# A change to a kernel

A Trainium2 kernel in raw Bass. Each change is traced through the code before it is run; then its result is given, and at the end why.

## The inputs

From the reference program:

~~~python
D_MODEL = 1024
BATCH = 1
SEQ = 512
DEPTH = 1
DEC_BATCH = 1
DEC_SEQ = 1024
PAST_LEN = 128
HEAD_DIM = 64
N_HEADS = D_MODEL // HEAD_DIM
A_HEADS = N_HEADS // 2
A_KV_HEADS = 2
A_GROUP = A_HEADS // A_KV_HEADS
A_RADIUS = 128
B_HEADS = N_HEADS - A_HEADS
B_DILATIONS = ((128, 1), (512, 4), (2048, 16))
A_WIDTH = A_HEADS * HEAD_DIM
A_KV_WIDTH = A_KV_HEADS * HEAD_DIM
B_WIDTH = B_HEADS * HEAD_DIM
MIX_WIDTH = A_WIDTH + B_WIDTH
IN_WIDTH = A_WIDTH + 2 * A_KV_WIDTH + 3 * B_WIDTH
N_EXPERTS = 16
N_GROUPS = 4
EXPERTS_PER_GROUP = N_EXPERTS // N_GROUPS
TOP_K = 2
D_EXPERT = 256
D_SHARED = 256
DEEPNORM_ALPHA = (2 * DEPTH) ** 0.25
DEEPNORM_BETA = (8 * DEPTH) ** -0.25
LN_EPS = 1e-5
RMS_EPS = 1e-6
kernel_name = "hybrid_bidir_window_dilated_moe_encoder"
_drawn_inputs = setup_inputs
def setup_inputs(seed: int = 0) -> dict:
    key = jax.random.key(seed)
    ks = jax.random.split(key, 22)
    nrm = jax.random.normal
    f32 = jnp.float32
    col_scale = jnp.concatenate([
        jnp.ones((A_WIDTH + A_KV_WIDTH,), f32),
        jnp.full((A_KV_WIDTH,), DEEPNORM_BETA, f32),
        jnp.ones((2 * B_WIDTH,), f32),
        jnp.full((B_WIDTH,), DEEPNORM_BETA, f32)])
    return {
        "x_prompt": nrm(ks[0], (BATCH, SEQ, D_MODEL), f32),
        "x_sample": nrm(ks[1], (DEC_BATCH, DEC_SEQ, D_MODEL), f32),
        "w_in": nrm(ks[2], (DEPTH, D_MODEL, IN_WIDTH), f32) * D_MODEL ** -0.5 * col_scale,
        "sink_a": nrm(ks[3], (DEPTH, A_HEADS), f32),
        "norm_a": 1.0 + 0.02 * nrm(ks[4], (DEPTH, A_WIDTH), f32),
        "norm_b": 1.0 + 0.02 * nrm(ks[5], (DEPTH, B_WIDTH), f32),
        "w_out": nrm(ks[6], (DEPTH, MIX_WIDTH, D_MODEL), f32) * MIX_WIDTH ** -0.5 * DEEPNORM_BETA,
        "ln1_g": 1.0 + 0.02 * nrm(ks[7], (DEPTH, D_MODEL), f32),
        "ln1_b": 0.02 * nrm(ks[8], (DEPTH, D_MODEL), f32),
        "w_router": nrm(ks[9], (D_MODEL, N_EXPERTS), f32) * D_MODEL ** -0.5,
        "router_bias": 0.01 * nrm(ks[10], (N_EXPERTS,), f32),
        "w_gate": nrm(ks[11], (DEPTH, N_EXPERTS, D_MODEL, D_EXPERT), f32) * D_MODEL ** -0.5,
        "w_up": nrm(ks[12], (DEPTH, N_EXPERTS, D_MODEL, D_EXPERT), f32) * D_MODEL ** -0.5,
        "w_down": nrm(ks[13], (DEPTH, N_EXPERTS, D_EXPERT, D_MODEL), f32) * D_EXPERT ** -0.5 * DEEPNORM_BETA,
        "ws_gate": nrm(ks[14], (DEPTH, D_MODEL, D_SHARED), f32) * D_MODEL ** -0.5,
        "ws_up": nrm(ks[15], (DEPTH, D_MODEL, D_SHARED), f32) * D_MODEL ** -0.5,
        "ws_down": nrm(ks[16], (DEPTH, D_SHARED, D_MODEL), f32) * D_SHARED ** -0.5 * DEEPNORM_BETA,
        "ln2_g": 1.0 + 0.02 * nrm(ks[17], (DEPTH, D_MODEL), f32),
        "ln2_b": 0.02 * nrm(ks[18], (DEPTH, D_MODEL), f32),
    }
def setup_inputs(seed=0):
    import zlib
    import numpy as np
    out = dict(_drawn_inputs(seed))
    spreads = {}
    factors = {}
    for name, (base, spread) in spreads.items():
        noise = np.random.default_rng([zlib.crc32(name.encode()), seed]).standard_normal(out[name].shape)
        drawn = base * np.exp(spread * noise) if base else spread * noise
        out[name] = __import__('jax').numpy.asarray(drawn.astype(out[name].dtype))
    for name, factor in factors.items():
        out[name] = (out[name] * factor).astype(out[name].dtype)
    return out
~~~

## The kernel

This version passes the check below. Parts that the changes do not touch are left out, as marked.

~~~python
import numpy as np
import concourse.bass as bass
from concourse import mybir
from contextlib import ExitStack
FP32 = mybir.dt.float32
FP32R = mybir.dt.float32r
I32 = mybir.dt.int32
U32 = mybir.dt.uint32
ALU = mybir.AluOpType
ACT = mybir.ActivationFunctionType
AX = mybir.AxisListType
P = 128
D = 1024
# ... lines 14 to 30 left out
LATE = TOKENS // ST - EARLY
# ... lines 32 to 35 left out
UNITS = 72
BLOCK = 8
GT = 512
PRE = 6
GROUPS = 9
LAST_GROUPS = 6
WO_UNITS = (36, 37, 38, 39, 40, 41, 42, 43, 50, 51, 52, 53, 54, 55, 56, 57)
MERGES = (46, 57, 62)
OT_UNIT = 55
OP_UNIT = 58
OP_UNITS = 12
OT0 = 10752
BIG = 3.0e38
def constants():
    h = np.arange(1, 17, dtype=np.float32)
    slopes = np.exp2(-8.0 * h / 16).astype(np.float32)
    p = np.arange(P)[:, None]
    hd8 = np.float32(8.0)
    def table(step, ok, slope, mult=None):
        t = -slope * np.abs(step).astype(np.float32)
        if mult is not None:
# ... lines 57 to 68 left out
    row = np.zeros((P, 512), np.float32)
# ... lines 70 to 77 left out
def encoder_layer(nc, x, w_in, sink, norm_a, norm_b, w_out, ln1_g, ln1_b, w_router, router_bias,
# ... lines 79 to 86 left out
    with ctx:
        def isb(name, *shape):
            return ctx.enter_context(nc.sbuf_tensor(name, list(shape), I32))
        def cut(tensor):
            at = [0]
            def take(*dims):
                n = int(np.prod(dims))
                v = tensor[:, at[0]:at[0] + n]
                at[0] += n
                assert at[0] <= tensor.shape[1], (tensor.name, at[0])
                if len(dims) == 2:
                    v = v.rearrange("p (a b) -> p a b", b=dims[1])
                if len(dims) == 3:
                    v = v.rearrange("p (a b c) -> p a b c", b=dims[1], c=dims[2])
                return v
# ... lines 102 to 105 left out
        take, _ = cut(keep)
        cst = take(512)
        ident, tri, iota_p = cst[:, 0:128], cst[:, 128:256], cst[:, 256:384]
# ... lines 109 to 136 left out
        def plain(a):
            return a.bitcast(FP32)
        RAW = 2 * D + KD * D
        with ExitStack() as phase:
# ... lines 141 to 169 left out
            t2 = take(2, 384)
            b_work = phase.enter_context(nc.sbuf_tensor("b_work", [P, 7088], FP32))
# ... lines 172 to 178 stand in the diff
        with ExitStack() as phase:
            raw_o_t = phase.enter_context(nc.sbuf_tensor("raw_o", [P, KD * D], FP32))
# ... lines 181 to 185 left out
            with ExitStack() as part:
                part.enter_context(nc.sbuf_tensor("oT0_space", [P, OT0], FP32))
                oT0_hi, oT0_lo = split_pair(part, "oT0", D)
# ... lines 189 to 209 left out
            oT_hi, oT_lo = split_pair(phase, "oT", 2 * D)
            def om_of(t, s):
                return x1T_flat if isinstance(t, int) and t == 1 else om[s]
        GU = KD * 2 * DE
        with ExitStack() as phase:
            phase.enter_context(nc.sbuf_tensor("xg2_space", [P, RAW + 8 * D], FP32))
            xg2 = split_pair(phase, "xgT2", KD * 2 * P)
        d_work = ctx.enter_context(nc.sbuf_tensor("d_work", [P, RAW + TILES * D], FP32))
        take, _ = cut(d_work)
# ... lines 219 to 257 left out
        take, move = cut(d_work)
# ... lines 259 to 265 left out
        bank = [ctx.enter_context(nc.psum_tensor(f"bank{b}", [P, 512], FP32)) for b in range(8)]
        names = """id_loaded c_loaded x_ld0 x_ld1 xt_made xts_ready
            v_made v_ready vb_st0 vb_st1 proj_made proj_hi proj_ready dup_done dup_q ta_loaded t1_loaded t2_loaded
            v1_loaded v2_loaded qk_made biased exp_done pT_made pT_ready pv_made o_ready q_placed steps_begun steps_late zeros_ready y_zeroed
            o_st0 o_st1 o_st2 wo_loaded wr_loaded ln1_loaded
            wv_ld0 wv_ld1 wv_ld2 wv_ld3 wv_ld4 wv_ld5 wv_ld6 wv_ld7 wv_hi wv_made xs_hi wraw_ld wq_hi wq_lo wo_hi wo_lo
            od_ld0 od_ld1 xr_ld0 xr_ld1 x1_st0 x1_st1 op_made res_done oT_made oT_hi oT_lo om_ready
            merge_need merge_exp merged squares rms_rstd ln_var ln_rstd x1_ready x1T_made x1T_ready
            lg_made lg_ready lgexp_done
            rows_ld rows1_ld base_ld acc_st acc_copied wg_ld wd_ld wg_hi wg_lo wd_hi wd_lo xgT_made xg_hi xg_lo gx_made sg_ready
            hx_made h_hi h_lo dx_made y_read0 y_read1 y_st0 y_st1
            cum_need cum_made cum_read ej_ready id_need idm_made table_ready ids_col dst_col gathers_begun stores_begun g_ld late_ld
            gcol_ready ln2_loaded z_var z_eps z_rstd fin_ready out_st0 out_st1""".split()
        names += [f"acc_ld{t}" for t in range(TILES)]
        S = {n: ctx.enter_context(nc.semaphore(n)) for n in names}
# ... lines 281 to 294 left out
        for g in range(3):
# ... lines 296 to 316 left out
            for half in range(2):
                hp = slice(HD * half, HD * half + HD)
                ks = KB[:, half, s0:s0 + L].rearrange("c (g r s) -> c r g s", r=4, s=P)
                for r in range(4):
                    off = P * (1 - b)
                    q = [(Q[(3 + g) % 2][:, 0] if half else Q4)[:, part, P * r:P * r + P] for part in range(2)]
                    kinds.append((2, half, q[0], q[1], [(L // 4, ks[:, r])], L // 4, t2[:, half, off:off + L // 4],
# ... lines 324 to 330 stand in the diff
                return stage_part, sums
            return stage_part.rearrange("p (r s) -> p r s", r=4), sums.rearrange("p (s r) -> p r s", r=4)
        FIRST = [("k", 0), ("k", 1), ("k", 2), ("q", 0), ("q", 1), ("k", 0)]
        def proj_plan(ranges):
            plan = {}
            for n, (a, b) in enumerate(ranges):
# ... lines 337 to 350 stand in the diff
            return (u - UNITS, i + 1, False) if not last else None
        LATE0 = EARLY + 6
# ... lines 353 to 360 left out
        def _(sp):
# ... lines 362 to 368 left out
            def wait(sem, value):
                sp.wait_ge(S[sem], value)
                if not isinstance(value, int):
                    sp.sem_inc(S["steps_begun"], 1)
            sp.dma_start(xin[:, 0, :], x_t[0]).then_inc(x_ld[0], 16)
            sp.dma_start(ident, const[:, 0:P]).then_inc(S["id_loaded"], 16)
# ... lines 375 to 382 left out
            def load_qa(i, m):
                wait("wq_lo", 2 * m)
                load_w(QA0 + i * HD, QA0 + 256 + i * HD)
            def load_qb(i, m):
                wait("wq_lo", 2 * m)
                load_w(QB0 + i * P, QB0 + HD + i * P)
            def load_kb(i, m):
                wait("wq_lo", 2 * m)
# ... lines 391 to 418 left out
            def dup(n, what, g, slot, keys):
                wait("proj_ready", n + 1)
                cols = slice(GT * g, GT * g + GT)
                for half in range(2):
                    rows = slice(HD * half, HD * half + HD)
                    for part in range(2):
                        src = plain(stage[part][rows, :])
                        if what == "k":
                            sp.dma_start(plain(keys[HD * part:HD * part + HD, half, cols]), src)\
                              .then_inc(S["dup_done"], 16)
                        else:
                            for other in range(2):
                                sp.dma_start(plain(Q[slot][HD * other:HD * other + HD, half, part, :]), src)\
                                  .then_inc(S["dup_q"], 16)
# ... lines 433 to 463 left out
            for n in range(PRE - 1):
# ... lines 465 to 467 left out
            def store_o(b, i):
                kind, g = BLOCKS[b]
                wait("o_ready", i * 18 + 2 * b + 2)
# ... lines 471 to 473 left out
            def dup_pair(n, i):
                what, g, slot = PROJ[n]
                dup(PRE + GROUPS * i + n, what, g, slot, KB)
# ... lines 477 to 479 left out
            def pair(i, last):
                if i == 0:
                    dup(PRE - 1, "k", 0, None, KB)
                else:
                    wait("qk_made", i * UNITS + 1)
                    dup(GROUPS * i + (PRE - 1), "q", 1, 1, None)
                load_v1(i)
                load_v2(i)
                wait("qk_made", i * UNITS + 8)
                dup_pair(0, i)
# ... lines 490 to 501 stand in the diff
                    sp.dma_start(raw_o[:, 4:8, :], w_out[512:1024].rearrange("(k p) n -> p k n", p=P))\
                      .then_inc(S["wo_loaded"], 16)
                store_o(2, i)
                if not last:
                    wait("biased", i * UNITS + 24)
                    sp.dma_start(tA, tab_a[i + 1]).then_inc(S["ta_loaded"], 16)
# ... lines 508 to 515 stand in the diff
                    sp.dma_start(odt[0], od_t[0]).then_inc(od_ld[0], 16)
                    dup_pair(5, i)
                else:
                    dup_pair(4, i)
                    store_o(3, i)
                    wait("qk_made", i * UNITS + 36)
                    load_qa(i + 1, 3 * i + 5)
                    wait("qk_made", i * UNITS + 40)
                    dup_pair(5, i)
                    store_o(4, i)
                store_o(5, i)
                if last:
                    sp.wait_ge(S["dup_q"], 128 * 6 * PAIRS)
                    sp.dma_start(odt[1], od_t[1]).then_inc(od_ld[1], 16)
                    sp.wait_ge(S["merged"], 1)
                    sp.dma_start(odt[0], od_t[2]).then_inc(od_ld[0], 16)
                if not last:
                    dup_pair(6, i)
                store_o(6, i)
                if not last:
                    wait("qk_made", i * UNITS + 56)
                    dup_pair(7, i)
                store_o(7, i)
                if not last:
                    wait("qk_made", i * UNITS + 68)
                    load_qb(i + 1, 3 * i + 6)
                    wait("biased", i * UNITS + 72)
                    sp.dma_start(t1, tab_1[i + 1]).then_inc(S["t1_loaded"], 16)
                    sp.dma_start(t2, tab_2[i + 1]).then_inc(S["t2_loaded"], 16)
                if last:
                    sp.wait_ge(S["merged"], 2)
                    sp.dma_start(odt[1], od_t[3]).then_inc(od_ld[1], 16)
                if last:
                    wait("qk_made", i * UNITS + 68)
# ... lines 550 to 555 left out
            wait("o_ready", 18 * PAIRS)
            sp.wait_ge(S["pT_ready"], UNITS * PAIRS)
# ... lines 558 to 564 left out
            def c_step(t, s, ok):
                if ok(2) and not (isinstance(t, int) and t < 2):
                    sp.wait_ge(S["merged"], t + 1)
# ... lines 568 to 622 left out
            wait("wg_lo", (more * 2 + 5) * KD)
            load_raw_gu(ws_gate, ws_up)
            def load_late(n):
                wait("xgT_made", (more * 2 + (EARLY + 4 + n)) * 2)
# ... lines 627 to 632 left out
            wait("wd_lo", more * 8 + 20)
# ... lines 634 to 636 left out
            wait("wg_lo", (more * 2 + 6) * KD)
            sp.dma_start(ln2g, ln2_g.partition_broadcast(P)).then_inc(S["ln2_loaded"], 16)
            sp.dma_start(ln2b, ln2_b.partition_broadcast(P)).then_inc(S["ln2_loaded"], 16)
            for half in range(2):
                wait("y_st0" if half == 0 else "y_st1", more * 32 + 64)
# ... lines 642 to 651 left out
        def _(pe):
            def transposes(src, banks, sem):
# ... lines 654 to 656 left out
                last.then_inc(sem, 1)
# ... lines 658 to 693 left out
            def proj(w, g, k, b):
                last = three(bank[b][:], w[0][:, k * P:k * P + P], w[1][:, k * P:k * P + P],
                             xT[:, g, 0, k, :], xT[:, g, 1, k, :], k == 0, k == KD - 1)
                if k == KD - 1:
                    last.then_inc(S["proj_made"], 1)
            pe.wait_ge(S["xts_ready"], TILES)
            pe.wait_ge(S["v_ready"], TILES)
            for n in range(PRE):
                what, g = FIRST[n]
                if n in (0, 3, 5):
                    pe.wait_ge(S["wq_lo"], (2, 0, 0, 4, 0, 6)[n])
                if n >= 2:
                    pe.wait_ge(S["proj_ready"], n - 1)
# ... lines 707 to 710 left out
            def qk(u, i, last):
                kind, half, q_hi, q_lo, k, n, tab, v = kinds[u]
                if u in KEYS:
                    first, per = KEYS[u]
                    pe.wait_ge(S["dup_done"], 64 * (first + (i * 3 if u else 0)))
                if u in QUERIES:
                    first, per = QUERIES[u]
                    pe.wait_ge(S["dup_q"], 128 * (first + i * 6))
                if kind == 2 and u % 4 == 0:
# ... lines 720 to 726 stand in the diff
                        o = o.rearrange("p (g s) -> p g s", s=P)
                    nc.tensor.matmul(o, q_hi, keys, start=True, stop=False)
                    end = nc.tensor.matmul(o, q_lo, keys, start=False, stop=True)
                    at += c
                end.then_inc(S["qk_made"], 1)
            def pT(u, i, last):
                kind, half, q_hi, q_lo, k, n, tab, v = kinds[u]
                pe.wait_ge(S["exp_done"], i * UNITS + u + 1)
                at = [sum(r for r, _ in v[:c]) for c in range(len(v))]
# ... lines 736 to 742 stand in the diff
                if u == 24:
                    pe.wait_ge(S["v1_loaded"], (i + 1) * 96)
                if u == 32:
                    pe.wait_ge(S["v2_loaded"], (i + 1) * 48)
                pe.wait_ge(S["pT_ready"], i * UNITS + u + 1)
                o = bank[4 + (u // 4) % 2][:, HD * (u % 4):HD * (u % 4) + HD]
                for c, (r, rows) in enumerate(v):
                    end = nc.tensor.matmul(o, probT[0:r, u % 2, P * c:P * c + P], rows,
                                           start=c == 0, stop=c == len(v) - 1)
                if u % 4 == 3:
                    end.then_inc(S["pv_made"], 1)
            def proj_steps(g, i, last):
# ... lines 755 to 762 stand in the diff
                pe.wait_ge(S["om_ready"], t + 1)
                if t > 2:
                    pe.wait_ge(S["oT_lo"], t)
                transposes(om_of(t, s), banks, S["oT_made"])
            def op_first(n):
                k, c = n % KD, n // KD
                if n == 0:
                    pe.wait_ge(S["oT_lo"], 1)
                if c == 0:
                    pe.wait_ge(S["wo_lo"], 2 * k + 2)
                last = three(bank[6 + c][:], oT0_hi[:, k * P:k * P + P], oT0_lo[:, k * P:k * P + P],
                             w_o[:, k, 0, 512 * c:512 * c + 512], w_o[:, k, 1, 512 * c:512 * c + 512],
                             k == 0, k == KD - 1)
                if n == 2 * KD - 1:
# ... lines 777 to 783 stand in the diff
                        pe.wait_ge(S["proj_ready"], PRE + GROUPS * i + LAST_GROUPS)
                        ot(0, 0, bank[6:8])
                    if last and OP_UNIT <= g < OP_UNIT + OP_UNITS:
                        op_first(g - OP_UNIT)
                    if (at := unit_at(g + 1, i, last)) is not None:
                        pT(*at)
                    pv(g, i)
# ... lines 791 to 796 left out
            pe.wait_ge(S["pT_ready"], UNITS * PAIRS)
            pe.wait_ge(S["wr_loaded"], 64)
            def dxt(src, half, q, n):
# ... lines 800 to 813 left out
                else:
                    pe.wait_ge(S["oT_lo"], TILES)
# ... lines 816 to 818 left out
            def op(t, s, first=False, between=None):
                pe.wait_ge(S["oT_lo"], t + 1)
# ... lines 821 to 823 left out
                if between is not None:
                    order.sort(key=lambda kc: kc[1])
                for k, c in order:
                    if between is not None and (k, c) == (0, 1):
                        between()
                    a, b = s * D + k * P, 512 * c
                    last = three(bank[c][:], oT_hi[:, a:a + P], oT_lo[:, a:a + P],
                                 w_o[:, k, 0, b:b + 512], w_o[:, k, 1, b:b + 512], k == 0, k == KD - 1)
                last.then_inc(S["op_made"], 1)
            def x1t(t, s, first=False, banks=bank[2:4]):
                pe.wait_ge(S["x1_ready"], t + 1)
                if not first:
                    pe.wait_ge(S["x1T_ready"], t)
                transposes(x1s[:, s, :], banks, S["x1T_made"])
            def rt(t, first=False):
                pe.wait_ge(S["x1T_ready"], t + 1)
# ... lines 840 to 976 left out
            end = more * 2 + (EARLY + 4 + LATE - 1)
            for half in range(2):
                ddn(end, LATE % 2, half, LATE0 + LATE - 1)
        @block.scalar
        def _(act):
            def copy(o, i):
                return nc.scalar.activation(o, i, ACT.Copy)
            def two_banks(dst, banks, sem):
                copy(dst[:, 0:4, :], banks[0][:].rearrange("p (k c) -> p k c", c=P))
                copy(dst[:, 4:8, :], banks[1][:].rearrange("p (k c) -> p k c", c=P)).then_inc(sem, 1)
# ... lines 987 to 989 left out
            def xt(t):
                act.wait_ge(S["xt_made"], t + 1)
                dst = xT[:, t // 4, 0, :, P * (t % 4):P * (t % 4) + P]
                for c in range(2):
                    last = copy(dst[:, 4 * c:4 * c + 4, :],
                                bank[2 * (t % 2) + c][:].rearrange("p (k c) -> p k c", c=P))
                last.then_inc(S["xs_hi"], 1)
            def vproj(t):
# ... lines 998 to 1000 left out
                copy(vst[:, s, 0:384], bank[4 + s][:, 0:384])
                copy(vst[:, s, 384:512], bank[6 + s][:, 0:P])
                copy(Va[:, t, :], bank[6 + s][:, P:2 * P]).then_inc(S["v_ready"], 1)
            def w_split(n, w):
                act.wait_ge(S["wraw_ld"], n * 32 + 32)
                for c in range(2):
                    copy(w[0][:, 512 * c:512 * c + 512], raw_w_t[:, 512 * c:512 * c + 512])\
# ... lines 1008 to 1010 left out
            for k in range(KD):
                act.wait_ge(S[f"wv_ld{k}"], 32)
                copy(wv_hi[:, 640 * k:640 * k + 640], raw_v[:, k, :]).then_inc(S["wv_hi"], 1)
# ... lines 1014 to 1021 left out
            def proj_high(n, b, mod4):
                act.wait_ge(S["proj_made"], n + 1)
                copy(*by_place(stage[0][:], bank[b][:], mod4)).then_inc(S["proj_hi"], 1)
            for n in range(PRE - 1):
                if n in (1, 2, 3):
                    act.wait_ge(S["dup_done"], 64 * n)
                if n == 4:
                    act.wait_ge(S["dup_q"], 128)
# ... lines 1030 to 1036 stand in the diff
                if what == "dup_q":
                    act.wait_ge(S["dup_q"], 128 * (i * 6 + first))
                else:
                    act.wait_ge(S["dup_done"], 64 * (i * 3 + first))
# ... lines 1041 to 1047 stand in the diff
                act.wait_ge(S["pv_made"], i * 18 + q + 1)
                copy(ost[q // 2 % 3][:, :, q % 2, 0:HD],
                     bank[4 + q % 2][:, 0:4 * HD].rearrange("p (t e) -> p t e", e=HD)).then_inc(S["o_ready"], 1)
            def wo_high(n):
                k, w = n // 2, slice(512 * (n % 2), 512 * (n % 2) + 512)
                if n == 0:
                    act.wait_ge(S["wo_loaded"], 96)
                nc.scalar.activation(w_o[:, k, 0, w], raw_o[:, k, w], ACT.Copy, scale=gains[:, k:k + 1])\
                  .then_inc(S["wo_hi"], 1)
# ... lines 1057 to 1063 stand in the diff
                    for n in range(LAST_GROUPS if last else GROUPS - 1):
                        if end[n] == g - 1:
                            stage_free(n, i)
                            proj_high(GROUPS * i + (PRE + n), (PROJ_BANK_LAST if last else PROJ_BANK)[n], PROJ[n][0] == "k")
# ... lines 1068 to 1074 stand in the diff
                    if last and g == OT_UNIT + 1:
                        oT_high(0, 0, bank[6:8], oT0_hi)
                    for t, m in enumerate(MERGES if last else ()):
                        if g == m + 1:
                            merge_exp(t)
                        if g == m + 5:
                            squares(t, t % 2, x1s[:, 1, 0:512])
# ... lines 1082 to 1085 left out
            def merge_exp(t):
                act.wait_ge(S["merge_need"], t + 1)
                nc.scalar.activation(mD, mD, ACT.Exp).then_inc(S["merge_exp"], 1)
            def squares(t, s, junk=bank[7][:]):
                act.wait_ge(S["merged"], t + 1)
                for h in range(2):
                    last = nc.scalar.activation(junk, om_of(t, s)[:, 512 * h:512 * h + 512], ACT.Square,
                                                scale=512 ** -0.5, accum_out=ssq[:, s, h:h + 1])
                    if h == 0:
                        act.drain()
                last.then_inc(S["squares"], 1)
            def scaled(t, s):
                act.wait_ge(S["rms_rstd"], t + 1)
                for h in range(2):
                    last = nc.scalar.activation(om_of(t, s)[:, 512 * h:512 * h + 512], om_of(t, s)[:, 512 * h:512 * h + 512],
                                                ACT.Copy, scale=rms[:, s, h:h + 1])
                last.then_inc(S["om_ready"], 1)
            def norm(t, s):
                squares(t, s)
                scaled(t, s)
            def high(dst, at, step, banks, sem):
                view = dst[:].rearrange("p (k c) -> p k c", c=step)[:, at // step:at // step + KD,
                                                                  at % step:at % step + P]
                copy(view[:, 0:4, :], banks[0][:].rearrange("p (k c) -> p k c", c=P))
                copy(view[:, 4:8, :], banks[1][:].rearrange("p (k c) -> p k c", c=P)).then_inc(sem, 1)
            def oT_high(t, s, banks=bank[5:7], hi=oT_hi):
                act.wait_ge(S["oT_made"], t + 1)
                high(hi, s * D, P, banks, S["oT_hi"])
            def lg(t):
                act.wait_ge(S["lg_made"], t + 1)
                copy(logits[:, t, :], bank[4][:, 0:NE]).then_inc(S["lg_ready"], 1)
            def x1t(t, banks=bank[2:4]):
                act.wait_ge(S["x1T_made"], t + 1)
                two_banks(x1T, banks, S["x1T_ready"])
            def store_x1(t, s):
                act.wait_ge(S["x1_ready"], t + 1)
# ... lines 1122 to 1125 left out
            def c_step(t, s, ok, n=4):
                if ok(1):
                    oT_high(t + 1, 1 - s, bank[2:4] if n == 0 else bank[4:6] if n == 1 else bank[5:7])
                if ok(2) and n > 0:
                    merge_exp(t + 2)
# ... lines 1131 to 1170 left out
            def dn_split(q, n):
# ... lines 1172 to 1178 left out
                for c in range(4):
                    copy(wd_hi[:, 512 * c:512 * c + 512], flat[:, 512 * c:512 * c + 512]).then_inc(S["wd_hi"], 1)
# ... lines 1181 to 1196 left out
            def d_step(q, s, n):
# ... lines 1198 to 1220 left out
                if n == 0:
                    lg(TILES - 1)
                    act.wait_ge(S["lg_ready"], TILES)
                    nc.scalar.activation(score.rearrange("p t e -> p (t e)"), logits.rearrange("p t e -> p (t e)"),
                                         ACT.Exp, scale=-1.0).then_inc(S["lgexp_done"], 1)
# ... lines 1226 to 1240 left out
                copy(h_hi[:, s * 512:s * 512 + 512], hx[:, s, :]).then_inc(S["h_hi"], 1)
# ... lines 1242 to 1280 left out
        def _(dve):
# ... lines 1282 to 1288 left out
            def xt(t):
                dve.wait_ge(S["xs_hi"], t + 1)
                for c in range(2):
                    hi, lo = (xT[:, t // 4, part, 4 * c:4 * c + 4, P * (t % 4):P * (t % 4) + P] for part in range(2))
                    last = V.tensor_tensor(lo, bank[2 * (t % 2) + c][:].rearrange("p (k c) -> p k c", c=P),
                                           plain(hi), ALU.subtract)
                last.then_inc(S["xts_ready"], 1)
            def w_split(n, w):
                for c in range(2):
                    dve.wait_ge(S["wq_hi"], n * 2 + (c + 1))
                    V.tensor_tensor(w[1][:, 512 * c:512 * c + 512], raw_w_t[:, 512 * c:512 * c + 512],
                                    plain(w[0][:, 512 * c:512 * c + 512]), ALU.subtract).then_inc(S["wq_lo"], 1)
            def proj_low(n, b, mod4):
# ... lines 1302 to 1304 left out
                V.tensor_tensor(lo, sums, plain(hi), ALU.subtract).then_inc(S["proj_ready"], 1)
            xt(0)
            xt(1)
            for k in range(KD):
                dve.wait_ge(S["wv_hi"], k + 1)
                V.tensor_tensor(wv_lo[:, 640 * k:640 * k + 640], raw_v[:, k, :],
                                plain(wv_hi[:, 640 * k:640 * k + 640]), ALU.subtract).then_inc(S["wv_made"], 1)
# ... lines 1312 to 1316 left out
            for n in range(PRE - 1):
# ... lines 1318 to 1320 left out
            def bias(u, i, last):
                kind, half, q_hi, q_lo, k, n, tab, v = kinds[u]
                if u in (0, 24, 32):
                    dve.wait_ge(S[("ta_loaded", "t1_loaded", "t2_loaded")[kind]], i * 16 + 16)
                if u % BLOCK == 0:
# ... lines 1326 to 1332 stand in the diff
            def pT(u, i):
                v, n = kinds[u][7], kinds[u][5]
                dve.wait_ge(S["pT_made"], i * UNITS + u + 1)
# ... lines 1336 to 1342 left out
            def wo_low(n):
                k, w = n // 2, slice(512 * (n % 2), 512 * (n % 2) + 512)
                dve.wait_ge(S["wo_hi"], n + 1)
                V.scalar_tensor_tensor(w_o[:, k, 1, w], raw_o[:, k, w], gains[:, k:k + 1],
                                       plain(w_o[:, k, 0, w]), ALU.mult, ALU.subtract).then_inc(S["wo_lo"], 1)
# ... lines 1348 to 1358 stand in the diff
                            proj_low(GROUPS * i + (PRE + n), (PROJ_BANK_LAST if last else PROJ_BANK)[n], PROJ[n][0] == "k")
                    if g in splits(last):
                        m = splits(last)[g]
                        w_split(3 * i + (3 + m), (w_q, w_k, w_q)[m])
                    if last and g in WO_UNITS:
                        wo_low(WO_UNITS.index(g))
                    if last and g == OT_UNIT + 1:
                        oT_low(0, 0, bank[6:8], oT0_hi, oT0_lo)
                    for t, m in enumerate(MERGES if last else ()):
                        if g == m:
                            if t == 0:
                                dve.wait_ge(S["wr_loaded"], 64)
                                V.tensor_scalar(nsink, nsink, -1.0, None, ALU.mult)
# ... lines 1372 to 1378 left out
            def low(dst, hi, at, step, banks, sem):
                dv, hv = (a[:].rearrange("p (k c) -> p k c", c=step)[:, at // step:at // step + KD,
                                                                   at % step:at % step + P]
                          for a in (dst, hi))
                for c in range(2):
                    last = V.tensor_tensor(dv[:, 4 * c:4 * c + 4, :],
                                           banks[c][:].rearrange("p (k c) -> p k c", c=P),
                                           plain(hv[:, 4 * c:4 * c + 4, :]), ALU.subtract)
                last.then_inc(sem, 1)
            def oT_low(t, s, banks=bank[5:7], hi=oT_hi, lo=oT_lo):
                dve.wait_ge(S["oT_hi"], t + 1)
                low(lo, hi, s * D, P, banks, S["oT_lo"])
# ... lines 1391 to 1398 left out
            def ln1_stats(t, s):
# ... lines 1400 to 1403 left out
                V.bn_aggr(mv[:, s, :], bst.rearrange("p a b -> p (a b)")).then_inc(S["ln_var"], 1)
            def ln1_apply(t, s, n):
                dve.wait_ge(S["ln_rstd"], t + 1)
                if n is not None:
                    dve.wait_ge(x1_st[s], n)
                    dve.wait_ge(S["x1T_made"], t - 1)
                V.scalar_tensor_tensor(res, res, mv[:, s, 0:1], ln1g, ALU.subtract, ALU.mult)
                dve.drain()
                V.scalar_tensor_tensor(x1s[:, s, :], res, rstd[:, s, :], ln1b, ALU.mult, ALU.add)\
                 .then_inc(S["x1_ready"], 1)
            def heads(s):
                return odt[s].rearrange("p (k h e) -> p k h e", k=3, e=OW)
            def merge_max(t, s, n):
# ... lines 1417 to 1421 left out
                V.tensor_tensor(mD[:, 0:2, :], mM, nm[:, 0:2, :], ALU.subtract)
                V.tensor_tensor(mD[:, 2, :], mM[:, 1, :], nm[:, 2, :], ALU.subtract)
                V.tensor_tensor(mD[:, 3, :], mM[:, 0, :], nsink, ALU.subtract).then_inc(S["merge_need"], 1)
            def merge_factors(t, s):
                dve.wait_ge(S["merge_exp"], t + 1)
# ... lines 1427 to 1436 left out
            def merge_rows(t, s, parts=(0, 1, 2)):
# ... lines 1438 to 1444 left out
                if 2 in parts:
# ... lines 1446 to 1448 left out
                    V.tensor_tensor(om_of(t, s)[:, 512:1024], om_of(t, s)[:, 512:1024], junk2, ALU.add).then_inc(S["merged"], 1)
# ... lines 1450 to 1510 left out
            def h_low(q, s):
                dve.wait_ge(S["h_hi"], q + 1)
                V.tensor_tensor(h_lo[:, s * 512:s * 512 + 512], hx[:, s, :],
                                plain(h_hi[:, s * 512:s * 512 + 512]), ALU.subtract).then_inc(S["h_lo"], 1)
# ... lines 1515 to 1701 left out
            end = more * 2 + (EARLY + 4 + LATE - 1)
# ... lines 1703 to 1710 left out
        def _(pool):
            G = nc.gpsimd
# ... lines 1713 to 1716 left out
            def c_step(t, s, ok, k=None):
                if ok(2):
                    pool.wait_ge(S["squares"], t + 3)
                    rsqrt(rms[:, s, :], ssq[:, s, :], eps_rms).then_inc(S["rms_rstd"], 1)
                if ok(-1):
                    pool.wait_ge(S["ln_var"], t)
                    rsqrt(rstd[:, 1 - s, :], mv[:, 1 - s, 1:2], eps_ln).then_inc(S["ln_rstd"], 1)
                if k is not None:
                    pool.wait_ge(S["wg_hi"], k + 1)
                    w = bass.ds(k * 512, 512)
                    G.tensor_tensor(gu1[1][:, w], raw_gu.rearrange("p k f -> p (k f)")[:, w],
                                    plain(gu1[0][:, w]), ALU.subtract).then_inc(S["wg_lo"], 1)
            def place_queries(i, g, last):
                slot, u = Q[(3 + g) % 2], i * UNITS + 24 + 16 * g
                for half in range(2):
                    pool.wait_ge(S["qk_made"], u + 4 * half + 4)
                    if half == 0 and g < 2:
                        pool.wait_ge(S["wq_lo"], 2 * (3 * i + 4 + (0 if last else g + 1)))
                    if half == 1:
                        pool.wait_ge(S["q_placed"], 6 * i + 2 * g + 1)
                    for part in range(2):
                        to = (slot[:, 0] if half else Q4)[:, part, :]
                        end = G.tensor_copy(to.rearrange("c (r s) -> c r s", r=4),
                                            plain(slot[:, half, part, :]).rearrange("c (s r) -> c r s", r=4))
                    end.then_inc(S["q_placed"], 1)
# ... lines 1742 to 1798 left out
            end = more * 2 + (EARLY + 3)
# ... lines 1800 to 1832 left out
~~~

## The check

Each version is built for the chip and then run in the instruction-level simulator with its race detector on. The run must end, and the outputs must be finite and agree with the reference within bounds. A version can fail by a data race, a semaphore race, a deadlock, NaN or inf, wrong values, a read of memory that it has not written, or a refusal by the build. The simulator fills memory that was never written with NaN and refuses most reads of bytes that still belong to an earlier tile. The race detector takes semaphore waits and drains, with what follows from them, as order. Queue order serves between TensorE's matmuls and transposes, except in the row-tile case below; on another engine it does not order a compute instruction's write after an earlier compute instruction's read, whatever the distance. It also counts as data races, when nothing orders them, two engines on one PSUM bank and 32-partition quadrant, reads included; two matmuls from different row tiles of one tiling mode into one bank and quadrant; and two Pool instructions in which different Q7 cores both read or both write the same 16 partitions, the cores being counted from each operand's start partition. A wait on an engine's compute instruction covers its earlier compute instructions. Most reads of SBUF or PSUM bytes last written under another tensor's name are refused, padding included.

## Change 1, to the kernel above

~~~diff
--- before.py
+++ after.py
@@ -172,7 +172,7 @@
             take, _ = cut(b_work)
             V1 = take(14, P)
             V2 = take(TILES, P)
-            prob = take(2, 384)
+            prob_all = take(2 * 384)
             probT = take(2, 384)
             ost = [take(4, 2, OW) for _ in range(3)]
             zeros = take(256)
@@ -324,7 +324,7 @@
                                   [(P, V2[:, s0 // P + r * nb + c, hp]) for c in range(nb)]))
         assert len(kinds) == UNITS
         BLOCKS = [(0, g) for g in range(3)] + [(k, g) for g in range(3) for k in (1, 2)]
-        PROJ = [("q", 2, 0), ("k", 1, None), ("q", 0, 1), ("k", 2, None), ("q", 1, 0), ("q", 2, 1),
+        PROJ = [("q", 2, 0), ("q", 0, 1), ("k", 1, None), ("k", 2, None), ("q", 1, 0), ("q", 2, 1),
                 ("k", 0, None), ("q", 0, 0), ("q", 1, 1)]
         def by_place(stage_part, sums, mod4):
             if not mod4:
@@ -337,14 +337,27 @@
                 for k in range(KD):
                     plan.setdefault(a + k * (b - a + 1) // KD, []).append((n, k))
             return plan
-        PLAN = proj_plan([(0, 5), (6, 11), (12, 17), (18, 24), (25, 31), (33, 40), (41, 51), (52, 61), (62, 71)])
-        PLAN_LAST = proj_plan([(0, 5), (6, 10), (11, 16), (17, 24), (25, 33), (35, 46)])
+        PLAN = proj_plan([(0, 6), (8, 13), (14, 18), (19, 24), (25, 31), (33, 40), (41, 51), (52, 61), (62, 71)])
+        PLAN_LAST = proj_plan([(0, 6), (8, 13), (14, 18), (19, 23), (24, 30), (32, 46)])
         def group_end(plan):
             return {n: max(s for s, ms in plan.items() if any(m[0] == n for m in ms))
                     for n in {m[0] for ms in plan.values() for m in ms}}
         def splits(last):
             end = group_end(PLAN_LAST if last else PLAN)
-            return {end[0] + 2: 0} if last else {end[0] + 2: 0, end[3] + 2: 1, end[5] + 2: 2}
+            return {end[0] + 1: 0} if last else {end[0] + 1: 0, end[3] + 2: 1, end[5] + 2: 2}
+        AHEAD3 = 25
+        def begun(g, i, last):
+            if last and g == AHEAD3:
+                steps = (2, 3)
+            else:
+                steps = (3,) if last and g > AHEAD3 else (2,)
+            return [at for at in (unit_at(g + d, i, last) for d in steps) if at is not None]
+        def score_at(u, last, n):
+            c = 256 * (u // 2 % 2) if last and u >= 24 else 0
+            return bank[u % 2][:, c:c + n]
+        def prob_at(u, last, n):
+            c = 256 * ((u - 24) % 3) if last and u >= 24 else 384 * (u % 2)
+            return prob_all[:, c:c + n]
         def unit_at(u, i, last):
             if u < UNITS:
                 return u, i, last
@@ -490,12 +503,12 @@
                 store_o(0, i)
                 if not last:
                     load_kb(i + 1, 3 * i + 4)
+                wait("qk_made", i * UNITS + 16)
                 dup_pair(1, i)
                 store_o(1, i)
-                wait("qk_made", i * UNITS + 16)
                 dup_pair(2, i)
                 if last:
-                    sp.wait_ge(S["proj_made"], PRE + GROUPS * i + 3)
+                    sp.wait_ge(S["proj_made"], PRE + GROUPS * i + 2)
                     for c, part in enumerate((w_out[0:256], w_out[256:512])):
                         sp.dma_start(raw_o[HD * c:HD * c + HD, 0:4, :],
                                      part.rearrange("(i p) n -> p i n", p=HD)).then_inc(S["wo_loaded"], 16)
@@ -508,8 +521,8 @@
                 dup_pair(3, i)
                 wait("qk_made", i * UNITS + 24)
                 if last:
+                    dup_pair(4, i)
                     store_o(3, i)
-                    dup_pair(4, i)
                     store_o(4, i)
                     sp.wait_ge(o_st[0], 16 * 11 + 16)
                     sp.wait_ge(o_st[1], 16 * 11 + 16)
@@ -720,7 +733,7 @@
                     pe.wait_ge(S["q_placed"], 6 * i + 2 * ((u - 32) // 16) + half + 1)
                 at = 0
                 for c, keys in k:
-                    o = bank[u % 2][:, at:at + c]
+                    o = score_at(u, last, n)[:, at:at + c]
                     if kind == 1:
                         o = o.rearrange("p (b r s) -> p b r s", r=4, s=16)
                     elif kind == 2:
@@ -736,7 +749,7 @@
                 for c in sorted(range(len(v)), key=lambda c: -v[c][0]):
                     r = v[c][0]
                     end = nc.tensor.transpose(bank[2 + u % 2][0:r, P * c:P * c + P],
-                                              prob[:, u % 2, at[c]:at[c] + r], ident)
+                                              prob_at(u, last, n)[:, at[c]:at[c] + r], ident)
                 end.then_inc(S["pT_made"], 1)
             def pv(u, i):
                 kind, half, q_hi, q_lo, k, n, tab, v = kinds[u]
@@ -755,8 +768,8 @@
                 for n, k in (PLAN_LAST if last else PLAN).get(g, []):
                     if k == 0:
                         pe.wait_ge(S["proj_ready"], GROUPS * i + (PRE + n - (n != 5)))
-                        if n in (2, 6, 7):
-                            pe.wait_ge(S["wq_lo"], i * 6 + (8, 10, 12)[(2, 6, 7).index(n)])
+                        if n in (1, 6, 7):
+                            pe.wait_ge(S["wq_lo"], i * 6 + (8, 10, 12)[(1, 6, 7).index(n)])
                     what, group, slot = PROJ[n]
                     proj(w_q if what == "q" else w_k, group, k, (PROJ_BANK_LAST if last else PROJ_BANK)[n])
             def ot(t, s, banks=bank[5:7]):
@@ -777,7 +790,7 @@
                     last.then_inc(S["op_made"], 1)
             def pair(i, last):
                 for g in range(UNITS):
-                    if (at := unit_at(g + 2, i, last)) is not None:
+                    for at in begun(g, i, last):
                         qk(*at)
                     proj_steps(g, i, last)
                     if last and g == OT_UNIT:
@@ -1030,7 +1043,7 @@
                 proj_high(n, FIRST_BANK[n], False)
                 if n == 2:
                     w_split(2, w_k)
-            STAGE_FREE = [("dup_q", 2), ("dup_q", 3), ("dup_done", 5), ("dup_q", 4), ("dup_done", 6),
+            STAGE_FREE = [("dup_q", 2), ("dup_q", 3), ("dup_q", 4), ("dup_done", 5), ("dup_done", 6),
                           ("dup_q", 5), ("dup_q", 6), ("dup_done", 7)]
             def stage_free(n, i):
                 what, first = STAGE_FREE[n] if i + n else ("dup_done", 4)
@@ -1041,7 +1054,7 @@
             def exps(u, i, last):
                 act.wait_ge(S["biased"], i * UNITS + u + 1)
                 n, o = kinds[u][5], ost[u // BLOCK % 3][:, u % 4, kinds[u][1], :]
-                nc.scalar.activation(prob[:, u % 2, 0:n], prob[:, u % 2, 0:n], ACT.Exp, scale=-1.0,
+                nc.scalar.activation(prob_at(u, last, n), prob_at(u, last, n), ACT.Exp, scale=-1.0,
                                      bias=o[:, HD:HD + 1], accum_out=o[:, HD + 1:HD + 2])\
                   .then_inc(S["exp_done"], 1)
             def results(q, i):
@@ -1057,7 +1070,7 @@
             def pair(i, last):
                 end = group_end(PLAN_LAST if last else PLAN)
                 for g in range(UNITS):
-                    if g == 0:
+                    if g == (0 if i else 2):
                         act.wait_ge(S["dup_done"], 64 * (i * 3 + (4 if i else 3)))
                         act.wait_ge(S["dup_q"], 128 * (i * 6 + (1 if i else 2)))
                         proj_high(GROUPS * i + PRE - 1, FIRST_BANK[PRE - 1], i == 0)
@@ -1068,7 +1081,7 @@
                     if g in splits(last):
                         m = splits(last)[g]
                         w_split(3 * i + (3 + m), (w_q, w_k, w_q)[m])
-                    if (at := unit_at(g + 2, i, last)) is not None:
+                    for at in begun(g, i, last):
                         exps(*at)
                     if last and g in WO_UNITS:
                         wo_high(WO_UNITS.index(g))
@@ -1326,7 +1339,7 @@
                     b = u // BLOCK
                     dve.wait_ge(S[("o_st0", "o_st1", "o_st2")[b % 3]], i * 48 + (b // 3 * 16 + 16))
                 dve.wait_ge(S["qk_made"], i * UNITS + u + 1)
-                V.tensor_tensor_reduce(out=prob[:, u % 2, 0:n], in0=bank[u % 2][:, 0:n], in1=tab,
+                V.tensor_tensor_reduce(out=prob_at(u, last, n), in0=score_at(u, last, n), in1=tab,
                                        scale=-(HD ** -0.5), scalar=BIG, op0=ALU.add, op1=ALU.min,
                                        accum_out=ost[u // BLOCK % 3][:, u % 4, half, HD:HD + 1])\
                  .then_inc(S["biased"], 1)
@@ -1348,11 +1361,11 @@
             def pair(i, last):
                 end = group_end(PLAN_LAST if last else PLAN)
                 for g in range(UNITS):
-                    if (at := unit_at(g + 2, i, last)) is not None:
+                    for at in begun(g, i, last):
                         bias(*at)
                     if (at := unit_at(g + 1, i, last)) is not None:
                         pT(*at[0:2])
-                    if g == 0:
+                    if g == (0 if i else 2):
                         proj_low(GROUPS * i + PRE - 1, FIRST_BANK[PRE - 1], i == 0)
                     for n in range(LAST_GROUPS if last else GROUPS - 1):
                         if end[n] == g - 1:
~~~

### Trace

1. The hunks, in order.
- `prob` becomes the flat `prob_all`, still 768 columns.
- `PROJ` entries 1 and 2 swap: n=1 is ("q",0,1), n=2 is ("k",1).
- `PLAN` and `PLAN_LAST` move, and split 0 is at `end[0] + 1` in place of `end[0] + 2`, still g=7; `begun`, `score_at`, `prob_at` are new.
- SP: `qk_made` wait of 16 moves ahead of `dup_pair(1, i)`.
- SP: the `raw_o` loads wait on `proj_made` +2 in place of +3.
- SP, last pair: `dup_pair(4, i)` precedes `store_o(3, i)`.
- PE `qk` writes `score_at` (banks 0, 1); PE `pT` reads `prob_at`.
- PE `wq_lo` wait moves from n=2 to n=1; `qk` runs over `begun`.
- `STAGE_FREE` entries 2 and 3 change.
- ACT `exps` uses `prob_at` and `begun`; `proj_high` of group 5 moves to g=2 for i=0.
- DVE `bias` likewise; `proj_low` of group 5 moves to g=2 for i=0.

2. `begun` in the last pair (i=3; `i * 18`, `16 * 11 + 16` give four pairs, base 216). g≤24 starts unit g+2, g=25 starts 27 and 28, g>25 starts g+3, up to 71 at g=68. Every unit appears once, in order, so `qk_made`, `biased` and `exp_done` keep their counts. Units 0 and 1 of the last pair start in pair 2 with `last` False and u<24, so both address helpers give the old place.

3. `score_at` for u≥24, last pair: bank u%2, column 256·(u//2%2). Units 24 to 28 give bank0+0, bank1+0, bank0+256, bank1+256, bank0+0. Columns differ, but the check counts two engines on one bank and quadrant as a race. The Trainium skill, "PSUM — Partial Sum Buffer", states the same: a different address in the same bank and quadrant still collides. So `qk(u)` on PE must be ordered after `bias(u-2)` on DVE, which reads `in0=score_at(u-2, ...)` in the same bank over all partitions.

4. What orders `qk(u)` after `bias(u-2)` at two units ahead? PE step g-1 runs `pT(g)`, which waits `exp_done >= base+g+1`; `exps(g)` waits `biased >= base+g+1`. Step g then issues `qk(g+2)`, behind a chain that reaches `bias(g)`, which is u-2. This holds for g≤24 and for `qk(27)` at g=25, which needs `bias(25)`.

5. At three ahead. At g=25 PE issues `qk(27)` then `qk(28)` into bank 0. The previous reader of bank 0 is `bias(26)`, issued by DVE in its step 24. Does any PE wait before `qk(28)` reach it?
- Step 24, `pT(25)`: `exp_done >= 242`, which reaches `bias(25)` only.
- Step 24, `pv(24)`: `pT_ready >= 241`, raised by DVE `pT(24)` in DVE step 23, after `bias(25)` and before `bias(26)`.
- Step 24, `proj_steps`: n=4, k=0 waits `proj_ready >= 27+6+4-1 = 36`, group n=2, whose range ends at g=18 and whose `proj_low` falls in DVE step 19.
- `v1_loaded`, `dup_done`, `dup_q`: raised by SP DMAs. The latest DVE instruction behind the printed ones that can be complete is `proj_low` n=3 (`dup_pair(3)`): plan (19,23) ends at 19+35//8 = 23, so it sits in DVE step 24, after `bias(26)`. PE learns of it only through a `dup_done` wait of 64·(6+9) if `KEYS` places that at a unit ≤28. `KEYS` is left out. Those keys are group 2, copied in DVE step 24; before the change the group ended at step 24 and was copied in DVE step 25, at about the moment `qk(28)` issued.
The first PE wait that certainly reaches `bias(26)` is `pT(26)` in step 25, which comes after `qk(28)`. By the printed lines, `qk(28)` writes bank 0 columns 0.. while `bias(26)` may read bank 0 columns 256...

6. A middle trip, independent of the doubt over `KEYS`. At g=40, `qk(43)` writes bank 1; `bias(41)` reads bank 1, issued in DVE step 38. PE before it: `pT(40)` reaches `bias(40)`; `pv(39)` waits `pT_ready >= base+40`, raised by DVE `pT(39)` in DVE step 38. In that step the DVE order is `bias(41)`, then `pT(39)`, and a wait on an engine's compute instruction covers its earlier compute instructions. So `bias(41)` is covered. In general, for g≥27, `qk(g+3)` follows `pv(g-1)`, which covers DVE step g-2 and its `bias(g+1)`. The steady state is ordered, which narrows step 5 to the transition.

7. The transition again. g=26: `qk(29)` needs `bias(27)`; `pv(25)` covers DVE step 24, holding `bias(26)` only, and `pT(26)` reaches `bias(26)`. `bias(27)` is in DVE step 25. `qk(29)` writes bank 1 column 0 (29//2=14, even) while `bias(27)` reads bank 1 column 256. The proj wait at step 25 does not exist (k=0 of n=4 is at g=24), and `proj_low` n=3 lies in DVE step 24, before `bias(27)`, so even the unseen `dup_done` wait cannot close this pair. g=27: `qk(30)` needs `bias(28)`; `pv(26)` covers DVE step 25 with `bias(27)` and `bias(28)`, ordered. Last trip, `qk(71)` at g=68 follows `pv(67)`, covering `bias(69)`. Two pairs remain unordered: `qk(28)` with `bias(26)`, and `qk(29)` with `bias(27)`.

8. `prob_at`, three slots of 256 for u≥24: unit 24 at 0, 25 at 256, 26 at 512, 27 at 0. `bias(u)` overwrites the slot of u-3, read by PE `pT(u-3)`. DVE step g-1 holds `pT(g)`, waiting `pT_made >= base+g+1`, ahead of `bias(g+3)`. At the switch, `bias(25)` at 256..512 overlaps unit 22 at 0..384, unit 23 at 384..640, and unit 24 if wider than 256. `bias(25)` is in DVE step 23, after DVE `pT(23)` in step 22, so units 22 and 23 are done. `bias(26)` at 512 follows too. `bias(28)` at g=25 reuses unit 25's slot, released by DVE `pT(25)` in step 24. The width n for kind 1 is left out; for kind 2 it is `L // 4`.

9. `STAGE_FREE`: `dup_q` counts 2 after `FIRST`, n=0 gives 3, n=1 gives 4; `dup_done` counts 4 after group 5, n=2 gives 5, n=3 gives 6. Entries ("dup_q",3), ("dup_q",4), ("dup_done",5), ("dup_done",6) match the new order.

10. Split 0: n=0 ends at 0+49//8 = 6, so `w_q` is rewritten at g=7, after `proj_high` n=0 (end = g-1) waited on `proj_made`. PE n=1 at g=8 waits `wq_lo >= i*6+8`. `dup_pair(1)` into Q slot 1 now waits `qk_made` 16. `proj_made >= 6+27+2` covers n=1, still the q projection the old +3 covered. The aliasing of `raw_o` is left out.

11. Group 5 at g=2 for i=0: n=0 starts at g=0 with `proj_ready >= 5`; its bank against `FIRST_BANK[5]` is left out. `QUERIES` and `KEYS` are left out, so the later arrival of ("k",1) cannot be checked for deadlock.

12. Weighing. Counts, prob slots and stage release close. The PSUM bank pairs at g=25 and g=26 of the last pair have no printed wait between PE's write and DVE's read; the `qk(29)` with `bias(27)` pair survives even the unseen `dup_done` wait. It is structural on every schedule. The forecast is a data race as a bank conflict on bank 0 or bank 1.

Verdict before the run: it fails with a data race (chance of passing: 14 in 100).

### Result

The version failed with a data race.

~~~text
PsumBankConflict: PSUM bank conflict (core 0): DVE READ(bank0) and the earlier PE WRITE(bank0) both use PSUM bank 0, partitions 0-31, and nothing orders them: the earlier instruction is PE instruction #3126 and engine DVE is only synchronized with PE instructions through #3112.
Prior Instruction I-4677 :  PE Matmult out=[dt.float32@bank0_set:[[512, 128], [1, 192]]] in=[dt.float32r@KB_set+1536:[[3072, 128], [16, 3], [128, 4], [1, 16]], dt.float32r@Q1_set+1536:[[2048, 128], [1, 128]]] start_tensor_calc=False stop_tensor_calc=True tile_size=(128, 128) tile_position=(0, 0)  update:S[qk_made]++1
Current Instruction I-10693 : DVE TENSOR_TENSOR_REDUCE_ADD_MIN wait:S[qk_made]>=243 out=[dt.float32@b_work_set+3840:[[7088, 128], [1, 256]], dt.float32@b_work_set+5192:[[7088, 128], [1, 1]]] in=[dt.float32@bank0_set+256:[[512, 128], [1, 256]], dt.float32@tB_set:[[1280, 128], [1, 256]], 300000000000000000000000000000000000000, -0.125] isa_opcode=174 verify=True op_name=TENSOR_TENSOR_REDUCE_ADD_MIN rd1_en=True subdim=0 shape=CustomDveShape.TTSS imm2=0.0 row=1 perf_max=0 stateful=False 
~~~

## Trying a fix

Step 5 found this pair. DVE's `qk_made` wait of 243 marks `bias(26)`, reading bank0+256; PE #3126, 192 columns at bank0+0, fits `qk(28)`. Step 7 adds `qk(29)` with `bias(27)`. PE must wait on `biased` for unit u-2 at both.

~~~diff
--- before.py
+++ after.py
@@ -732,4 +732,6 @@
                 if kind == 2 and u % 4 == 0:
                     pe.wait_ge(S["q_placed"], 6 * i + 2 * ((u - 32) // 16) + half + 1)
+                if last and u in (AHEAD3 + 3, AHEAD3 + 4):
+                    pe.wait_ge(S["biased"], i * UNITS + u - 1)
                 at = 0
                 for c, keys in k:
~~~

The waits are 243 and 244 on `biased`, covering `bias(26)` and `bias(27)`; from `qk(30)` on, `pv` already gives the order. Neither bias needs a score issued after the new wait, so no cycle appears, and DVE alone raises `biased`, in queue order. Lookahead stays at three. The remaining risk is a second fault in the last pair, around left-out banks, `KEYS` or aliased loads, that the first stop hid. Chance of passing: 82 in 100.

The patched version passed the check.

The pass confirms that the missing order was the fault and that the patched version has no deadlock or other fault that the check finds; the patched version was not run on a chip. The patch cures the fault, keeps three units ahead and gives up the overlap of those bias reads with the two scores and with the work queued behind them on PE. "PE must wait on `biased`" is too strong: issuing each after `pT(u-2)`, which waits `exp_done`, would also serve. The second wait was not tested alone.

## Why change 1 failed

The deciding rule, from the check and the Trainium skill, "PSUM — Partial Sum Buffer": two engines may not use one bank and quadrant at once, even on disjoint columns. A chip would be harmed whenever the two overlap: that page reports error status 1004 and mostly wrong reads (not run). Before the change `qk(g+2)` followed `pT(g)`, whose `exp_done` wait reaches `bias(g)`, the last reader of that bank.

The trace in hindsight. Step 5 decided it, using step 3's rule that disjoint columns still collide; steps 3 and 5 hold.

Step 5 left a doubt over the left-out `KEYS`; the first result shows that no `dup_done` wait orders `qk(28)` after `bias(26)`. Step 12 leaned on step 7's pair, `qk(29)` with `bias(27)`, which the message does not report. The patched version orders both pairs, so no run shows the second alone. It passes with no wait added for later units, as step 6 argued for the steady state. Steps 8, 10 and 11 rested on left-out widths, aliasing and tables; the pass shows that none of these hid a failure in the patched version.

To carry over. When a change deepens a pipeline's look-ahead over rotating PSUM buffers, count banks and quadrants, not column ranges, and find what orders each matmul after the previous reader there. Trace the trips where the depth switches separately, because the steady state can be ordered while those trips are not.
